# A change to a kernel

A Trainium2 kernel in raw Bass. Each change is traced through the code before it is run; then its result is given, and at the end why.

## The inputs

From the reference program:

~~~python
D_MODEL = 1024
BATCH = 1
SEQ = 512
DEPTH = 2
GRID_W = 64
CTX_LEN = 256
HEAD_DIM = 64
NORM_EPS = 1e-6
NA_HEADS = 8
NA_WIN_ROWS = 8
NA_WIN_COLS = 16
NA_W = NA_HEADS * HEAD_DIM
SW_HEADS = 8
SW_KV_HEADS = 2
SW_WINDOW = 128
SW_BLOCK = 128
SW_QW = SW_HEADS * HEAD_DIM
SW_KVW = SW_KV_HEADS * HEAD_DIM
ROPE_THETA = 10000.0
ROPE_FREQS = HEAD_DIM // 4
CONV_WIDTH = 512
CONV_K = 3
D_FF = -(-8 * D_MODEL // (3 * 256)) * 256
N_BRANCHES = 3
IN_SPLITS = (NA_W, NA_W, NA_W, SW_QW, SW_KVW, SW_KVW, CONV_WIDTH, CONV_WIDTH, CONV_WIDTH, N_BRANCHES * D_MODEL)
N_IN = sum(IN_SPLITS)
kernel_name = "hybrid_dit_natten_swa_shortconv"
_drawn_inputs = setup_inputs
def setup_inputs(seed: int = 0) -> dict:
    key = jax.random.key(seed)
    ks = jax.random.split(key, 20)
    f32 = jnp.float32
    def nrm(k, shape, scale):
        return jax.random.normal(k, shape, f32) * scale
    return {
        "x": nrm(ks[0], (BATCH, SEQ, D_MODEL), 1.0),
        "c": nrm(ks[1], (BATCH, D_MODEL), 1.0),
        "ctx": nrm(ks[2], (BATCH, CTX_LEN, D_MODEL), 1.0),
        "c_ctx": nrm(ks[3], (D_MODEL,), 1.0),
        "w_ada": nrm(ks[4], (DEPTH, D_MODEL, 6 * D_MODEL), 0.5 * D_MODEL ** -0.5),
        "b_ada": nrm(ks[5], (DEPTH, 6 * D_MODEL), 0.02),
        "norm1_g": 1.0 + nrm(ks[6], (DEPTH, D_MODEL), 0.02),
        "norm2_g": 1.0 + nrm(ks[7], (DEPTH, D_MODEL), 0.02),
        "w_in": nrm(ks[8], (DEPTH, D_MODEL, N_IN), D_MODEL ** -0.5),
        "b_gate": nrm(ks[9], (DEPTH, N_BRANCHES * D_MODEL), 0.02),
        "na_rpb": nrm(ks[10], (DEPTH, NA_HEADS, 2 * NA_WIN_ROWS - 1, 2 * NA_WIN_COLS - 1), 0.1),
        "sw_sink": nrm(ks[11], (DEPTH, SW_HEADS), 1.0),
        "conv_w": nrm(ks[12], (DEPTH, CONV_K, CONV_WIDTH), CONV_K ** -0.5),
        "w_br_a": nrm(ks[13], (DEPTH, NA_W, D_MODEL), NA_W ** -0.5),
        "w_br_b": nrm(ks[14], (DEPTH, SW_QW, D_MODEL), SW_QW ** -0.5),
        "w_br_c": nrm(ks[15], (DEPTH, CONV_WIDTH, D_MODEL), CONV_WIDTH ** -0.5),
        "w_o": nrm(ks[16], (DEPTH, D_MODEL, D_MODEL), D_MODEL ** -0.5),
        "w_ffn_up": nrm(ks[17], (DEPTH, D_MODEL, 2 * D_FF), D_MODEL ** -0.5),
        "w_ffn_down": nrm(ks[18], (DEPTH, D_FF, D_MODEL), D_FF ** -0.5),
        "final_norm_g": 1.0 + nrm(ks[19], (D_MODEL,), 0.02),
    }
def setup_inputs(seed=0):
    import zlib
    import numpy as np
    out = dict(_drawn_inputs(seed))
    spreads = {}
    factors = {'norm1_g': 5.477,
     'norm2_g': 26.578,
     'b_gate': 8.0,
     'na_rpb': 64.0,
     'sw_sink': 8.0,
     'final_norm_g': 7.929}
    for name, (base, spread) in spreads.items():
        noise = np.random.default_rng([zlib.crc32(name.encode()), seed]).standard_normal(out[name].shape)
        drawn = base * np.exp(spread * noise) if base else spread * noise
        out[name] = __import__('jax').numpy.asarray(drawn.astype(out[name].dtype))
    for name, factor in factors.items():
        out[name] = (out[name] * factor).astype(out[name].dtype)
    return out
~~~

## The kernel

This version passes the check below. Parts that the changes do not touch are left out, as marked.

~~~python
from contextlib import ExitStack
import concourse.bass as bass
from concourse import mybir
F32 = mybir.dt.float32
F32R = mybir.dt.float32r
ALU = mybir.AluOpType
ACT = mybir.ActivationFunctionType
AX = mybir.AxisListType
P = 128
D_MODEL = 1024
KC = D_MODEL // P
SEQ = 512
CTX = 256
TALL = SEQ + CTX
DEPTH = 2
GRID_W = 64
ROWS = SEQ // GRID_W
HD = 64
NA_HEADS = 8
WIN_ROWS, WIN_COLS = 8, 16
RPB = (2 * WIN_ROWS - 1) * (2 * WIN_COLS - 1)
RPB_W = 2 * WIN_COLS - 1
SW_HEADS = 8
PAIRS = 4
# ... lines 25 to 32 left out
QSCALE = HD ** -0.5
RPB_PAD = 8
SEG = (WIN_ROWS - 1) * RPB_W + 32
CT_QA, CT_KA, CT_VA, CT_QB, CT_KB, CT_VB, CT_X, CT_GB, CT_GC, CT_ZG = 0, 4, 8, 12, 16, 17, 18, 22, 26, 30
V_BADA, V_N1, V_N2, V_BGATE, V_CONV, V_FINAL, V_C, V_CC, V_END = 0, 48, 56, 64, 88, 100, 108, 116, 124
SH1, SC1, G1, SH2, SC2, G2 = range(6)
BAND0, BAND_END, CTX_END, SINK = 128, 512, 768, 768
class Stage:
    def __init__(self, name, layer, trips, blocks, ada, counts):
        self.name, self.layer, self.trips = name, layer, trips
# ... lines 43 to 45 left out
        self.per = len(blocks)
        self.ada = ada
        self.counts = counts
        self.base = {}
    def pos(self, tag):
        return self.tags.index(tag)
# ... lines 52 to 55 left out
    tiles = []
# ... lines 57 to 67 left out
    _, _, width, band, _ = tile
    cols = [(v, BAND_END - width - BAND0 + P * n) for n, v in enumerate(band)]
    cols += [(4, BAND_END - BAND0), (5, BAND_END - BAND0 + P)]
    return [cols[n:n + 2] for n in range(0, len(cols), 2)]
def plan():
    stages = []
    def add(name, layer, trips, blocks=(), ada=None, **counts):
        if ada:
            counts.update(ada_rows_copied=ada[2], ada_cols_done=ada[2], ada_cols_added=ada[2])
        stages.append(Stage(name, layer, trips, list(blocks), ada, counts))
# ... lines 78 to 81 left out
    for l in range(DEPTH):
        nt = len(attention_tiles("A", l))
        ga = sum(len(chunk_groups(t)) for t in attention_tiles("A", l))
# ... lines 85 to 101 stand in the diff
            y_step=3, c_done=1, c_hi=1, c_lo=1)
        add("mergeC", l, 8, with_ada(merge) if ahead else merge, (l + 1, 0, 1) if ahead else None,
# ... lines 104 to 117 left out
    for st in stages:
        st.block = block
        block += st.trips * st.per
        st.base = dict(totals)
# ... lines 122 to 124 left out
def build(nc, x, c, ctx, c_ctx, w_ada, b_ada, norm1_g, norm2_g, w_in, b_gate, rpb, sw_sink, conv_w,
          w_br_a, w_br_b, w_br_c, w_o, w_up, w_down, final_g, ident_in, masks_a, masks_b, rope_in, comb_in,
          out):
    stage_of, stages, totals = plan()
# ... lines 129 to 131 left out
    for st, i, k in blocks:
# ... lines 133 to 135 left out
    for b, (st, i, k) in enumerate(blocks):
# ... lines 137 to 140 left out
    with stack:
        def sb(where, name, shape, dt=F32):
            return where.enter_context(nc.sbuf_tensor(name, shape, dt))
        def sem(name):
            return stack.enter_context(nc.semaphore(name))
        x_t = sb(stack, "x_t", [P, KC, TALL])
        h_hi = sb(stack, "h_hi", [P, KC, TALL], F32R)
        h_lo = sb(stack, "h_lo", [P, KC, TALL], F32R)
# ... lines 149 to 151 left out
        ident = sb(stack, "ident", [P, P])
# ... lines 153 to 175 left out
        with ExitStack() as r:
# ... lines 177 to 185 stand in the diff
                q_lo = sb(r2, "q_lo_t", [P, TALL], F32R)
                k_hi = sb(r2, "k_hi_t", [P, 640 + CTX], F32R)
                k_lo = sb(r2, "k_lo_t", [P, 640 + CTX], F32R)
                v_hi = sb(r2, "v_hi_t", [P, TALL], F32R)
                v_lo = sb(r2, "v_lo_t", [P, TALL], F32R)
# ... lines 191 to 193 left out
                    probs = sb(r3, "probs", [P, 2, 2, 644])
# ... lines 195 to 199 left out
                    v_fm = sb(r3, "v_fm", [P, TALL])
# ... lines 201 to 216 left out
        with ExitStack() as r:
            r.enter_context(nc.sbuf_tensor("under_y", [P, 3 * TALL], F32))
            y_fm = sb(r, "y_fm", [P, KC, SEQ])
            y_tok = sb(r, "y_tok", [P, 2, D_MODEL])
        psum = stack.enter_context(nc.psum_tensor("psum", [P, 8 * 512], F32))
        def bank(n, width=512):
            return psum[:, 512 * n:512 * n + width]
# ... lines 224 to 235 left out
        s_ms = sem("mean_square_step")
# ... lines 237 to 241 left out
        s_rpb = sem("rpb_loaded")
# ... lines 243 to 247 left out
        WI = w_in.rearrange("l (kc p) (ct f) -> l ct p kc f", p=P, f=P)
# ... lines 249 to 256 left out
        def block_source(st, i, k):
            l, name = st.layer, st.name
            slot = w_raw[:, st.slots[k], :]
            def cols(kc):
                return slot[:, 0:kc * P].rearrange("p (kc f) -> p kc f", f=P)
            tag = st.tags[k]
            if st.ada and tag[0] == "a":
                al, first, n = st.ada
# ... lines 265 to 272 stand in the diff
                d = cols(KC // 2)
                first = KC // 2 * int(tag[1])
# ... lines 275 to 298 left out
        def block_at(st, i, k):
            if isinstance(i, int):
                b = st.block + i * st.per + k
                if b >= len(blocks):
                    return None
                return (*blocks[b], b)
            assert k < 2 * st.per
            return (st, i + k // st.per, k % st.per, i * st.per + (st.block + k))
# ... lines 307 to 313 left out
        def passes(eng, st, body, first=0):
            for i in range(first):
                body(i)
            if st.trips > first + 1:
                with eng.Fori(first, st.trips - 1) as i:
                    body(i)
            body(st.trips - 1)
        def at(st, name, i, k):
            return i * st.counts[name] + (st.base.get(name, 0) + k)
        def wait(eng, st, name, i, k=None):
            v = at(st, name, i, st.counts[name] if k is None else k)
            if not (isinstance(v, int) and v <= 0):
                eng.wait_ge(s[name], v)
        def wait_block(eng, st, i, k):
            eng.wait_ge(s_block, block_at(st, i, k)[3] + 1)
        def wait_lo(eng, b):
            if isinstance(b, int) and b < by_vector:
                eng.wait_ge(s_wlov, b + 1)
            else:
                eng.wait_ge(s_wlo, b + 1)
        def slot_distance(blk):
            st, i, k, b = blk
# ... lines 336 to 341 stand in the diff
        def wait_total(eng, st, name):
            v = st.base.get(name, 0)
            if v > 0:
                eng.wait_ge(s[name], v)
        def segs(width):
            return [(0, 0, SEQ)] + ([(1, SEQ, TALL)] if width == TALL else [])
        def width_of(l):
            return TALL if l == 0 else SEQ
        def perm(ap):
            return ap.rearrange("p (r c) -> p c r", c=GRID_W)
        def grid(ap):
            return ap.rearrange("p (c r) -> p c r", r=ROWS)
        def chunk(t, i, k, n=2):
            if isinstance(i, int):
                return t[:, n * i + k, :]
            return t[:, :, :].rearrange("p (c k) t -> p c k t", k=n)[:, i, k, :]
        def x_chunk(i, k, n):
            return chunk(x_t, i, k, n)
        def tile_of(t, i):
            return t[:, i, :]
        pair = tile_of
        def ada_col(l, e, piece, i, k):
# ... lines 364 to 370 left out
        def sink_col(l, e, i):
            return sink[:, l, 4 * e:4 * e + 4].rearrange("p (a b) -> p a b", b=1)[:, i, :]
# ... lines 373 to 396 stand in the diff
                    pieces.append((perm(d[:, 0:SEQ])[:, c0:c0 + P // ROWS, :], grid(src)))
                else:
                    pieces.append((d[:, q0:q0 + P], src))
            return pieces
        block = stack.enter_context(nc.Block())
        @block.sync
        def _(sp):
# ... lines 404 to 425 left out
            def load(blk):
# ... lines 427 to 430 left out
                if not (isinstance(last, int) and last < 0):
                    sp.wait_ge(s_whi, last + 1)
                    wait_lo(sp, last)
                for dst, src in block_source(st, i, k):
                    sp.dma_start(dst, src).then_inc(s_load[st.slots[k]], 16)
            first = stage_of["ada", 0]
# ... lines 437 to 454 stand in the diff
            for n in range(2):
                sp.wait_ge(s_out[n], 16 * (SEQ // P // 2))
        @block.gpsimd
        def _(pool):
# ... lines 459 to 486 left out
            for st in stages:
                if st.name == "out" or (st.name == "down1"):
                    number += 1
                    if st.name == "out":
                        wait(pool, stage_of["split", st.layer], "h_lo_done", 3)
                    else:
                        wait(pool, stage_of["up1", st.layer], "act_lo", HALF_FF - 1)
                    new_sum(number)
# ... lines 495 to 505 stand in the diff
                        ins.then_inc(s["bias_done"], 1)
                    for k in range(st.per):
# ... lines 508 to 524 stand in the diff
                b = block_at(st, i, k)[3]
# ... lines 526 to 540 left out
            def project(*args, **kw):
                for _ in steps(*args, **kw):
                    pass
            def together(*parts):
                for _ in zip(*parts):
                    pass
                for part in parts:
                    for _ in part:
                        pass
# ... lines 550 to 596 left out
            def stage_norm(st, width, number):
# ... lines 598 to 601 left out
                pe.wait_ge(s["sq_added"], sums[before, (number - 1) // 2 if number == 1 else (number - 2) // 2])
# ... lines 603 to 638 stand in the diff
                        if gg >= 2:
# ... lines 640 to 657 stand in the diff
                        if g == len(groups) - 1:
                            ins.then_inc(s["o_done"], 1)
                    turn(0)
# ... lines 661 to 679 stand in the diff
                wait(pe, merge, "mix_done", 7)
                if merge.ada:
                    wait(pe, merge, "ada_cols_added", 7)
            def stage_bkv(st):
# ... lines 684 to 690 stand in the diff
                width = width_of(st.layer)
                def body(i):
                    wait(pe, st, "o_lo", i, 0)
                    project(st, i, 0, 0, h_hi, h_lo, 4, width, last=False)
                    project(st, i, 1, 0, h_hi, h_lo, 4, width, first=False, kc0=4)
                    attention(st, "B", i)
                passes(pe, st, body)
# ... lines 698 to 709 stand in the diff
                    wait(pe, st, "gate_ready", i, 0)
                    project(st, i, st.pos("z"), 0, h_hi, h_lo, KC, width)
# ... lines 712 to 721 left out
                def body(i):
                    wait(pe, st, "c_done", i, 0)
                    for k in range(3):
                        project(st, i, k, 2 * k, h_hi, h_lo, KC, width)
# ... lines 726 to 730 left out
                def body(i):
                    for k in range(2):
                        wait(pe, st, "x_updated", i, k - 1)
                        project(st, i, k, 2 * k, h_hi, h_lo, KC, width,
                                ready=ready if isinstance(i, int) and i == 0 and k == 0 else None)
# ... lines 736 to 772 left out
            for l in range(DEPTH):
# ... lines 774 to 780 stand in the diff
                stage_merge(stage_of["mergeB", l])
                stage_c(stage_of["C", l])
# ... lines 783 to 798 left out
        def _(act):
# ... lines 800 to 810 left out
            def copy(dst, src, scale=1.0):
                return act.activation(dst, src, ACT.Identity, scale=scale)
            warmed = [0]
            def warm(function):
                n = warmed[0]
                warmed[0] += 1
                act.activation(warm_sb[:, n:n + 1], ones[:, 0:1], function)
# ... lines 818 to 852 left out
            def stage_norm(st, width, number, shift):
                root(width, number)
                def body(i):
                    for k in range(2):
                        wait(act, st, "normed", i, k + 1)
                        for e, t0, t1 in segs(width):
                            ins = act.activation(chunk(h_hi, i, k)[:, t0:t1], normed_t[:, k, t0:t1], ACT.Identity,
                                                 bias=ada_col(st.layer, e, shift, i, k))
                        ins.then_inc(s["h_hi_done"], 1)
                passes(act, st, body)
            def qk_hi(pieces, name, scale):
# ... lines 864 to 873 stand in the diff
                        return
# ... lines 875 to 884 stand in the diff
                    groups = chunk_groups(tile)
# ... lines 886 to 892 stand in the diff
                        turned(1)
                    exps(n + 1, 1)
                    if len(groups) > 2:
                        turned(2)
                    g0 += len(groups)
                    wait(act, st, "o_done", i, n + 1)
# ... lines 899 to 921 stand in the diff
# ... lines 922 to 925 left out
            def stage_bkv(st):
# ... lines 927 to 929 left out
                swap_halves(st, 0, bank(2))
                wait(act, st, "rope_step", 0)
# ... lines 932 to 942 stand in the diff
                    split_hi(block_at(st, i, 2))
# ... lines 944 to 988 left out
                def body(i):
                    for k in range(2):
                        copy(chunk(h_hi, i, k)[:, 0:width], chunk(merged, i, k)[:, 0:width])\
                            .then_inc(s["h_hi_done"], 1)
                passes(act, st, body)
            def stage_tiles(st):
                def body(i):
                    half = st.per // 2
                    for k in range(st.per):
                        split_hi(block_at(st, i, k + 2))
                        if st.ada and st.tags[k][0] == "a" and int(st.tags[k][1:]) % 2:
                            ada_rows(st, i, int(st.tags[k][1:]) // 2)
                    if "sq_ready" in st.counts:
                        squares(st, i, 2, "x_updated")
                passes(act, st, body)
            def stage_up(st):
                width = width_of(st.layer)
                warm(ACT.Silu)
                def body(i):
# ... lines 1008 to 1010 left out
                    act.activation(silu_sb[:, 0:width], psum[:, 0:width], ACT.Silu).then_inc(s["silu_done"], 1)
                    split_hi(block_at(st, i, 3))
                    wait(act, st, "act_done", i)
                    copy(tile_of(a_hi, i)[:, 0:width], act_sb[:, 0:width]).then_inc(s["act_hi"], 1)
# ... lines 1015 to 1022 stand in the diff
                stage_merge(stage_of["mergeB", l])
                stage_c(stage_of["C", l])
# ... lines 1025 to 1038 left out
        def _(dve):
            prime(dve, "ada_cols_added", "masked", "o_lo", "mix_done", "mixed", "u_done", "c_done", "x_updated",
                  "act_done", "h_lo_done", "c_lo", "act_lo")
            def rest(dst, src, hi, scale=1.0):
                return dve.scalar_tensor_tensor(dst, src, scale, hi.bitcast(F32), ALU.mult, ALU.subtract)
# ... lines 1044 to 1091 left out
            def stage_norm(st, width, number, which, shift):
                modulation(st, which, (SC1, SC2)[which], (V_N1, V_N2)[which], number)
                inverse(width, number)
                def body(i):
# ... lines 1096 to 1102 left out
                    for k in range(2):
# ... lines 1104 to 1109 left out
                        ins.then_inc(s["h_lo_done"], 1)
                passes(dve, st, body)
            def qk_lo(st, i, his, pieces, name, scale):
                wait(dve, st, name + "_hi", i)
# ... lines 1114 to 1130 stand in the diff
                           .then_inc(s["sunk"], 1)
                        wait(dve, st, "sunk", i, e + 1)
                    if width:
                        if kind == "A":
                            at_ = psum[:, base + BAND_END - width:base + BAND_END]
# ... lines 1136 to 1143 left out
                        dve.tensor_tensor(at_, at_, by, ALU.add).then_inc(s["masked"], 1)
# ... lines 1145 to 1148 left out
                def normalise(n):
# ... lines 1150 to 1152 left out
                    for e in range(2):
                        wait(dve, st, "inv_done", i, 2 * n + e + 1)
                        c0 = BAND_END - tiles[n][2] - BAND0
                        part = probs[:, n % 2, e, c0:CTX_END - BAND0]
                        dve.tensor_scalar(part, part, rinv[:, n % 2, e:e + 1], None, ALU.mult)\
                           .then_inc(s["p_done"], 1)
                if kind == "A":
# ... lines 1160 to 1173 stand in the diff
                    for g in range(1, len(groups)):
                        turned(g)
                    g0 += len(groups)
                    wait(dve, st, "o_hi", i, n + 1)
                    for (dst, src), (hi, _) in zip(out_pieces(br_lo, kind, i, n, tile[0]),
# ... lines 1179 to 1191 stand in the diff
                dve.tensor_tensor(rc[:], src, rope[:, 0, :], ALU.mult).then_inc(s["rope_step"], 1)
                dve.tensor_tensor(rs[:], swap[:], rope[:, 1, :], ALU.mult).then_inc(s["rope_step"], 1)
                wait(dve, st, "rope_step", i, 2)
                dve.tensor_tensor(rc[:], rc[:], rs[:], ALU.add).then_inc(s["rope_step"], 1)
                wait(dve, st, "rope_step", i, 3)
            def stage_bkv(st):
# ... lines 1198 to 1204 stand in the diff
                    rotate(st, i, bank(0))
                    qk_lo(st, i, [(q_hi[:, a:b], None) for a, b in parts],
                          [(q_lo[:, a:b], rc[:] if a == 0 else bank(1, CTX)) for a, b in parts], "q", QSCALE)
                    attention(st, "B", i)
# ... lines 1209 to 1265 left out
                def body(i):
                    for k in range(2):
                        wait(dve, st, "h_hi_done", i, k + 1)
                        rest(chunk(h_lo, i, k)[:, 0:width], chunk(merged, i, k)[:, 0:width],
                             chunk(h_hi, i, k)[:, 0:width]).then_inc(s["h_lo_done"], 1)
# ... lines 1271 to 1284 left out
            def stage_up(st):
# ... lines 1286 to 1295 left out
                passes(dve, st, body)
# ... lines 1297 to 1303 stand in the diff
                stage_merge(stage_of["mergeB", l])
# ... lines 1305 to 1321 left out
    ident = np.eye(P, dtype=np.float32)
# ... lines 1323 to 1338 left out
def kernel(**inputs):
# ... lines 1340 to 1344 left out
    def give(name, a):
        a = np.ascontiguousarray(a)
        arrays[f"in_{name}"] = a
        args.append(nc.dram_tensor(f"in_{name}", a.shape, mybir.dt.from_np(a.dtype), kind="ExternalInput").ap())
# ... lines 1349 to 1360 left out
~~~

## The check

Each version is built for the chip and then run in the instruction-level simulator with its race detector on. The run must end, and the outputs must be finite and agree with the reference within bounds. A version can fail by a data race, a semaphore race, a deadlock, NaN or inf, wrong values, a read of memory that it has not written, or a refusal by the build. The simulator fills memory that was never written with NaN and refuses most reads of bytes that still belong to an earlier tile.

## Change 1, to the kernel above

~~~diff
--- before.py
+++ after.py
@@ -85,17 +85,21 @@
         gb = sum(len(chunk_groups(t)) for t in attention_tiles("B", l))
         now, ahead = l == 0, l + 1 < DEPTH
         add("norm1", l, 4, normed=2, h_hi_done=2, h_lo_done=2)
-        att = dict(q_hi=1, q_lo=1, scores_done=2 * nt, max_done=2 * nt, exp_done=2 * nt,
+        att = dict(scores_done=2 * nt, max_done=2 * nt, exp_done=2 * nt,
                    masked=8, inv_done=2 * nt, p_done=2 * nt, o_done=nt, o_hi=nt, o_lo=nt)
-        add("A", l, PAIRS, [("q", 2), ("k", 0), ("v", 1)], k_hi=1, k_lo=1, v_copied=1, vt_done=1,
-            v_hi=1, v_lo=1, bias_done=1, pt_done=ga, pt_hi=ga, pt_lo=ga, **att)
+        qkv = [("q", 2), ("k", 0), ("v", 1)]
+        made = dict(q_hi=1, q_lo=1, k_hi=1, k_lo=1, v_copied=1)
+        used = dict(vt_done=1, v_hi=1, v_lo=1, bias_done=1, pt_done=ga, pt_hi=ga, pt_lo=ga, **att)
+        add("A0", l, 1, qkv, **made)
+        add("A", l, PAIRS - 1, qkv, **made, **used)
+        add("Az", l, 1, **used)
         merge = [("z", 0), ("m", 1)]
         add("mergeA", l, 8, with_ada(merge) if now else merge, (l, ADA_FIRST, 1) if now else None,
             gate_ready=1, mix_done=1)
         add("Bkv", l, 1, [("k", 0), ("v", 1)], k_hi=1, k_lo=1, v_copied=1, vt_done=1, v_hi=1,
             v_lo=1, swapped=1, rope_step=3)
         add("B", l, PAIRS, [("q0", 0), ("q1", 1)], pt_done=gb, pt_hi=gb, pt_lo=gb, swapped=1, rope_step=3,
-            sunk=2, **att)
+            sunk=2, q_hi=1, q_lo=1, **att)
         add("mergeB", l, 8, with_ada(merge) if now else merge, (l, ADA_FIRST + 8, 1) if now else None,
             gate_ready=1, mix_done=1, mixed=1)
         add("C", l, 4, [("x", 2), ("c", 0), ("b", 1)], cx_copied=1, u_done=1,
@@ -177,9 +181,12 @@
             br_hi = sb(r, "br_hi", [P, PAIRS, TALL], F32R)
             br_lo = sb(r, "br_lo", [P, PAIRS, TALL], F32R)
             with ExitStack() as r2:
-                rpb_back = sb(r2, "rpb_back", [P, NA_HEADS, SEG])
-                rpb_seg = sb(r2, "rpb_seg", [P, NA_HEADS, 256])
-                bias = sb(r2, "bias", [P, 3, 2, 2 * P])
+                rpb_seg = sb(r2, "rpb_seg", [P, NA_HEADS, SEG])
+                v_fm_a = sb(r2, "v_fm_a", [P, TALL])
+                with ExitStack() as r3:
+                    rpb_back = sb(r3, "rpb_back", [P, NA_HEADS, SEG])
+                with ExitStack() as r3:
+                    bias = sb(r3, "bias", [P, 3, 2, 2 * P])
             merged = sb(r, "merged", [P, KC, TALL])
             with ExitStack() as r2:
                 q_hi = sb(r2, "q_hi_t", [P, TALL], F32R)
@@ -265,8 +272,8 @@
                 unit, half = int(tag[1:]) // 2, int(tag[1:]) % 2
                 return [(slot.rearrange("p (kc f) -> p kc f", f=ADA_W),
                          WADA[al, i * n + (first + unit), :, 4 * half:4 * half + 4])]
-            if name == "A":
-                return [(cols(KC), WI[l, i + dict(q=CT_QA, k=CT_KA, v=CT_VA)[tag]])]
+            if name in ("A0", "A"):
+                return [(cols(KC), WI[l, i + dict(q=CT_QA, k=CT_KA, v=CT_VA)[tag] + (1 if name == "A" else 0)])]
             if name == "Bkv":
                 return [(cols(KC), WI[l, dict(k=CT_KB, v=CT_VB)[tag]])]
             if name == "B":
@@ -336,6 +343,11 @@
             return distance[b] if isinstance(b, int) else distance[st.block + st.per + k]
         def h_ready(st):
             return lambda eng, kc: wait(eng, st, "h_lo_done", kc // 2, kc % 2 + 1)
+        def wait_before(eng, st, name, i):
+            if name in st.counts:
+                wait(eng, st, name, i, 0)
+            else:
+                wait_total(eng, st, name)
         def prime(eng, *names):
             for name in names:
                 eng.sem_inc(s[name], PRIMED[name])
@@ -373,24 +385,28 @@
         def rpb_runs(i, e):
             seg = rpb_seg[:, :, :].rearrange("p (i e) w -> p i e w", e=2)[:, i, e, :]
             return bass.AP(seg.tensor, seg.offset, [list(seg.ap[0]), [1, 32], [RPB_W, ROWS]])
-        def q_pieces_a(dst, width):
-            out_ = [(grid(dst[:, 0:SEQ]), perm(bank(0)))]
-            return out_ + ([(dst[:, SEQ:TALL], bank(1, CTX))] if width == TALL else [])
+        def score_base(kind, e):
+            return 768 + 512 * e if kind == "A" else 1024 * (1 + e)
+        def turn_bank(kind, g):
+            return (6, 4 if kind == "A" else 0)[g % 2]
+        def out_bank(kind, n):
+            return (7, 5 if kind == "A" else 1)[n % 2]
+        def q_pieces_a(dst, width, b):
+            out_ = [(grid(dst[:, 0:SEQ]), perm(bank(b)))]
+            return out_ + ([(dst[:, SEQ:TALL], bank(b + 1, CTX))] if width == TALL else [])
         def k_pieces_a(dst):
             src = perm(bank(2))
             return [(grid(dst[:, 64:64 + SEQ]), src), (grid(dst[:, 0:64]), src[:, 56:64, :]),
                     (grid(dst[:, 576:640]), src[:, 0:8, :]), (dst[:, 640:640 + CTX], bank(3, CTX))]
-        def v_pieces(kind):
-            if kind == "B":
-                return [(v_fm[:, :], psum[:, 2048:2048 + TALL])]
-            src = perm(bank(4))
-            return [(grid(v_fm[:, 64:SEQ]), src[:, 0:56, :]), (grid(v_fm[:, 0:64]), src[:, 56:64, :]),
-                    (v_fm[:, SEQ:TALL], bank(5, CTX))]
+        def v_pieces_a():
+            src = perm(bank(0))
+            return [(grid(v_fm_a[:, 64:SEQ]), src[:, 0:56, :]), (grid(v_fm_a[:, 0:64]), src[:, 56:64, :]),
+                    (v_fm_a[:, SEQ:TALL], bank(1, CTX))]
         def out_pieces(dst, kind, i, n, q0):
             pieces = []
             for e in range(2):
                 part = slice(HD * e, HD * e + HD)
-                src = bank((7, 1)[n % 2])[part, P * e:P * e + P]
+                src = bank(out_bank(kind, n))[part, P * e:P * e + P]
                 d = dst[part, i, :]
                 if kind == "A" and q0 < SEQ:
                     c0 = q0 // ROWS
@@ -437,18 +453,18 @@
             load(block_at(first, 0, 0))
             load(block_at(first, 0, 1))
             for st in stages:
-                if st.name == "A":
-                    wait_total(sp, st, "masked")
-                    wait(sp, stage_of["norm1", st.layer], "h_lo_done", 3)
-                    for h in range(NA_HEADS):
-                        off = RPB_PAD + (st.layer * NA_HEADS + h) * RPB - 8
-                        src = bass.AP(rpb.tensor, off, [[1, P // ROWS], [RPB_W, ROWS], [1, SEG]])
-                        sp.dma_start(rpb_back[:, h, :], src).then_inc(s_rpb, 16)
                 def body(i, st=st):
                     for k in range(st.per):
                         load(block_at(st, i, k + 2))
                 if st.per:
                     passes(sp, st, body)
+                if st.name == "A0":
+                    wait_total(sp, st, "masked")
+                    wait(sp, stage_of["norm1", st.layer], "h_lo_done", 0, 1)
+                    for h in range(NA_HEADS):
+                        off = RPB_PAD + (st.layer * NA_HEADS + h) * RPB - 8
+                        src = bass.AP(rpb.tensor, off, [[1, P // ROWS], [RPB_W, ROWS], [1, SEG]])
+                        sp.dma_start(rpb_back[:, h, :], src).then_inc(s_rpb, 16)
             for t in range(SEQ // P):
                 sp.wait_ge(s_ytok, t + 1)
                 sp.dma_start(out[0, t * P:(t + 1) * P, :], y_tok[:, t % 2, :]).then_inc(s_out[t % 2], 16)
@@ -495,11 +511,12 @@
                 if st.name == "load":
                     add_squares(st, 0, 8)
                 def body(i, st=st):
-                    if st.name == "A":
+                    if st.name in ("A", "Az"):
+                        pair_ = i if st.name == "A" else PAIRS - 1
                         wait(pool, st, "masked", i, 0)
                         for v in range(3):
                             for e in range(2):
-                                run = rpb_runs(i, e)
+                                run = rpb_runs(pair_, e)
                                 ins = pool.tensor_tensor(
                                     bias[:, v, e, :].rearrange("p (b r) -> p b r", r=8), run,
                                     mask_a[:, v, :].rearrange("p (b r) -> p b r", r=8), ALU.add)
@@ -508,17 +525,16 @@
                         split_lo(block_at(st, i, k + 2))
                     if st.name in ("out", "down1"):
                         add_squares(st, i, 2)
-                if st.name == "A":
+                if st.per or st.name == "Az":
+                    passes(pool, st, body)
+                if st.name == "A0":
                     pool.wait_ge(s_const, 16 * CONSTS)
                     pool.wait_ge(s_rpb, 16 * NA_HEADS * (st.layer + 1))
-                    wait(pool, stage_of["norm1", st.layer], "h_lo_done", 3)
                     back = rpb_back[:, :, :]
-                    pool.tensor_copy(rpb_seg[:, :, 0:SEG],
+                    pool.tensor_copy(rpb_seg[:, :, :],
                                      bass.AP(back.tensor, back.offset + SEG - 1,
                                              [list(back.ap[0]), [SEG, NA_HEADS], [-1, SEG]])).then_inc(s_rpbf, 1)
                     pool.wait_ge(s_rpbf, st.layer + 1)
-                if st.per:
-                    passes(pool, st, body)
         @block.tensor
         def _(pe):
             def steps(st, i, k, dst, rhs_hi, rhs_lo, nk, width, first=True, last=True, kc0=0, ready=None):
@@ -603,36 +619,54 @@
                 for _, t0, t1 in segs(width):
                     ins = pe.matmul(psum[:, t0:t1], ones[:], ssum[:, t0:t1], start=True, stop=True)
                 ins.then_inc(s_sumsq, 1)
-            def stage_v(st, i):
-                wait(pe, st, "v_copied", i)
+            def values_turn(st, i, v_fm_, b):
+                wait_before_next(st, i)
                 for t in range(6):
-                    ins = pe.transpose(psum[:, 6 * 512 + t * P:6 * 512 + (t + 1) * P], v_fm[:, t * P:(t + 1) * P],
+                    ins = pe.transpose(psum[:, b * 512 + t * P:b * 512 + (t + 1) * P], v_fm_[:, t * P:(t + 1) * P],
                                        ident[:])
                 ins.then_inc(s["vt_done"], 1)
-            def attention(st, kind, i):
+            def wait_before_next(st, i):
+                if st.name == "Bkv":
+                    wait(pe, st, "v_copied", i)
+                else:
+                    wait_before(pe, st, "v_copied", i)
+            def attention(st, kind, i, ahead=None, tail=None):
                 tiles = attention_tiles(kind, st.layer)
+                N = len(tiles)
                 def scores(n):
                     q0, k0, width, _, _ = tiles[n]
                     for e in range(2):
-                        base = 1024 * (1 + e)
+                        base = score_base(kind, e)
                         rows_ = slice(HD * e, HD * e + HD)
                         if n > 0:
                             wait(pe, st, "exp_done", i, 2 * (n - 1) + e + 1)
-                        for m, (q, kk) in enumerate(((q_hi, k_hi), (q_hi, k_lo), (q_lo, k_hi))):
-                            if width:
-                                pe.matmul(psum[:, base + BAND_END - width:base + BAND_END],
-                                          q[rows_, q0:q0 + P], kk[rows_, k0:k0 + width],
-                                          start=m == 0, stop=m == 2)
-                            ins = pe.matmul(psum[:, base + BAND_END:base + CTX_END], q[rows_, q0:q0 + P],
-                                            kk[rows_, 640:640 + CTX], start=m == 0, stop=m == 2)
+                        for first, keys, count in ((BAND_END - width, k0, width), (BAND_END, 640, CTX)):
+                            for m, (q, kk) in enumerate(((q_hi, k_hi), (q_hi, k_lo), (q_lo, k_hi))):
+                                if count:
+                                    ins = pe.matmul(psum[:, base + first:base + first + count],
+                                                    q[rows_, q0:q0 + P], kk[rows_, keys:keys + count],
+                                                    start=m == 0, stop=m == 2)
                         ins.then_inc(s["scores_done"], 1)
-                wait(pe, st, "q_lo", i)
+                def fill(part, count):
+                    for _ in range(count if part else 0):
+                        next(part, None)
+                share = [KC * (n + 1) // (N - 1) - KC * n // (N - 1) for n in range(N - 1)][::-1] + [0]
+                if kind == "A":
+                    wait_before(pe, st, "q_lo", i)
+                    wait_before(pe, st, "k_lo", i)
+                else:
+                    wait(pe, st, "q_lo", i)
                 scores(0)
+                if kind == "A":
+                    values_turn(st, i, v_fm_a, 0)
                 g0 = 0
                 for n, tile in enumerate(tiles):
-                    if n + 1 < len(tiles):
+                    if n + 1 < N:
                         scores(n + 1)
                     groups = chunk_groups(tile)
+                    if n == 0 and kind == "A":
+                        wait(pe, st, "v_lo", i)
+                    fill(ahead, max(share[n] - 1, 0))
                     wait(pe, st, "p_done", i, 2 * n + 2)
                     def turn(g):
                         gg = g0 + g
@@ -640,18 +674,19 @@
                             wait(pe, st, "pt_lo", i, gg - 1)
                         for m, (_, col) in enumerate(groups[g]):
                             for e in range(2):
-                                ins = pe.transpose(bank((6, 0)[gg % 2])[:, (2 * m + e) * P:(2 * m + e + 1) * P],
-                                                   probs[:, n % 2, e, col:col + P], ident[:])
+                                ins = pe.transpose(
+                                    bank(turn_bank(kind, gg))[:, (2 * m + e) * P:(2 * m + e + 1) * P],
+                                    probs[:, n % 2, e, col:col + P], ident[:])
                         ins.then_inc(s["pt_done"], 1)
                     def values(g):
                         gg = g0 + g
                         wait(pe, st, "pt_lo", i, gg + 1)
-                        if g == 0 and n >= 2:
-                            wait(pe, st, "o_lo", i, n - 1)
+                        if g == 0:
+                            wait(pe, st, "o_lo", i, max(n - 1, 0))
                         for m, (v, _) in enumerate(groups[g]):
                             cols = slice(2 * m * P, 2 * m * P + 2 * P)
                             for w, (vv, pp) in enumerate(((v_hi, pt_hi), (v_hi, pt_lo), (v_lo, pt_hi))):
-                                ins = pe.matmul(bank((7, 1)[n % 2], 2 * P), vv[:, v * P:(v + 1) * P],
+                                ins = pe.matmul(bank(out_bank(kind, n), 2 * P), vv[:, v * P:(v + 1) * P],
                                                 pp[:, gg % 2, cols],
                                                 start=g == 0 and m == 0 and w == 0,
                                                 stop=g == len(groups) - 1 and m == len(groups[g]) - 1 and w == 2)
@@ -661,19 +696,27 @@
                     for g in range(len(groups)):
                         if g + 1 < len(groups):
                             turn(g + 1)
+                        if g == 0:
+                            fill(ahead, min(share[n], 1))
+                        if n == N - 1:
+                            fill(tail, KC // 2 if g == 0 else 2)
                         values(g)
+                    if n == N - 1:
+                        fill(tail, KC)
                     g0 += len(groups)
+            def stage_a0(st):
+                width = width_of(st.layer)
+                ready = h_ready(stage_of["norm1", st.layer])
+                pe.wait_ge(s_ms, 2 * st.layer + 1)
+                together(*[steps(st, 0, st.pos(tag), b, h_hi, h_lo, KC, w, ready=ready)
+                           for tag, b, w in (("q", 4, width), ("k", 2, TALL), ("v", 0, TALL))])
             def stage_a(st):
                 width = width_of(st.layer)
-                wait(pe, stage_of["norm1", st.layer], "h_lo_done", 3)
-                def body(i):
-                    wait(pe, st, "o_lo", i, 0)
-                    for k, w in enumerate((width, TALL, TALL)):
-                        project(st, i, k, 2 * k, h_hi, h_lo, KC, w)
-                    stage_v(st, i)
-                    wait(pe, st, "k_lo", i)
-                    wait(pe, st, "v_lo", i)
-                    attention(st, "A", i)
+                def body(i):
+                    attention(st, "A", i, ahead=steps(st, i, st.pos("q"), 0, h_hi, h_lo, KC, width),
+                              tail=steps(st, i, st.pos("k"), 2, h_hi, h_lo, KC, TALL))
+                    wait(pe, st, "q_lo", i)
+                    project(st, i, st.pos("v"), 0, h_hi, h_lo, KC, TALL)
                 passes(pe, st, body)
             def after_merge(name, l):
                 merge = stage_of[name, l]
@@ -684,7 +727,7 @@
                 after_merge("mergeA", st.layer)
                 project(st, 0, 0, 2, h_hi, h_lo, KC, TALL)
                 project(st, 0, 1, 4, h_hi, h_lo, KC, TALL)
-                stage_v(st, 0)
+                values_turn(st, 0, v_fm, 6)
                 wait(pe, st, "k_lo", 0)
                 wait(pe, st, "v_lo", 0)
             def stage_b(st):
@@ -698,12 +741,9 @@
             def stage_merge(st):
                 width = width_of(st.layer)
                 kind = st.name[5]
-                prev = stage_of["C" if kind == "C" else kind, st.layer]
-                name = "c_lo" if kind == "C" else "o_lo"
-                if kind == "C":
-                    wait(pe, prev, "c_lo", 3)
-                else:
-                    wait(pe, prev, "o_lo", 3)
+                prev, done = {"A": ("Az", "o_lo"), "B": ("B", "o_lo"), "C": ("C", "c_lo")}[kind]
+                prev = stage_of[prev, st.layer]
+                wait(pe, prev, done, prev.trips - 1)
                 def body(i):
                     if st.ada:
                         ada_half(st, i, 0)
@@ -774,7 +814,9 @@
                 if l == 0:
                     stage_ada(stage_of["ada", l])
                 stage_norm(stage_of["norm1", l], TALL, 2 * l + 1)
+                stage_a0(stage_of["A0", l])
                 stage_a(stage_of["A", l])
+                attention(stage_of["Az", l], "A", 0)
                 stage_merge(stage_of["mergeA", l])
                 stage_bkv(stage_of["Bkv", l])
                 stage_b(stage_of["B", l])
@@ -864,10 +906,10 @@
                 for dst, src in pieces:
                     ins = copy(dst, src, scale)
                 ins.then_inc(s[name], 1)
-            def stage_vt(st, i):
+            def values_hi(st, i, b):
                 wait(act, st, "vt_done", i)
-                copy(v_hi[:], psum[:, 6 * 512:6 * 512 + TALL]).then_inc(s["v_hi"], 1)
-            def attention(st, kind, i):
+                copy(v_hi[:], psum[:, b * 512:b * 512 + TALL]).then_inc(s["v_hi"], 1)
+            def attention(st, kind, i, first_done=None, before_last=None):
                 tiles = attention_tiles(kind, st.layer)
                 def exps(n, e):
                     if n >= len(tiles):
@@ -875,10 +917,12 @@
                     wait(act, st, "max_done", i, 2 * n + e + 1)
                     c0, c1 = BAND_END - tiles[n][2], SINK + (kind == "B")
                     act.activation(probs[:, n % 2, e, c0 - BAND0:c1 - BAND0],
-                                   psum[:, 1024 * (1 + e) + c0:1024 * (1 + e) + c1], ACT.Exp,
+                                   psum[:, score_base(kind, e) + c0:score_base(kind, e) + c1], ACT.Exp,
                                    bias=nmax[:, n % 2, e:e + 1],
                                    accum_out=rsum[:, n % 2, e:e + 1]).then_inc(s["exp_done"], 1)
                 exps(0, 0)
+                if kind == "A":
+                    values_hi(st, i, 0)
                 exps(0, 1)
                 g0 = 0
                 for n, tile in enumerate(tiles):
@@ -886,7 +930,9 @@
                     def turned(g):
                         wait(act, st, "pt_done", i, g0 + g + 1)
                         w = 2 * P * len(groups[g])
-                        copy(pt_hi[:, (g0 + g) % 2, 0:w], bank((6, 0)[(g0 + g) % 2], w)).then_inc(s["pt_hi"], 1)
+                        copy(pt_hi[:, (g0 + g) % 2, 0:w], bank(turn_bank(kind, g0 + g), w)).then_inc(s["pt_hi"], 1)
+                    if n == len(tiles) - 1 and before_last:
+                        before_last()
                     turned(0)
                     exps(n + 1, 0)
                     if len(groups) > 1:
@@ -899,23 +945,35 @@
                     for dst, src in out_pieces(br_hi, kind, i, n, tile[0]):
                         ins = copy(dst, src)
                     ins.then_inc(s["o_hi"], 1)
+                    if n == 0 and first_done:
+                        first_done()
+            def v_out(st, i):
+                wait_block(act, st, i, st.pos("v"))
+                for dst, src in v_pieces_a():
+                    ins = copy(dst, src)
+                ins.then_inc(s["v_copied"], 1)
+            def stage_a0(st):
+                wait(act, stage_of["norm1", st.layer], "h_lo_done", 3)
+                wait_block(act, st, 0, st.pos("q"))
+                qk_hi(q_pieces_a(q_hi, width_of(st.layer), 4), "q_hi", QSCALE)
+                wait_block(act, st, 0, st.pos("k"))
+                qk_hi(k_pieces_a(k_hi), "k_hi", 1.0)
+                v_out(st, 0)
+                split_hi(block_at(st, 0, 3))
+                split_hi(block_at(st, 0, 4))
             def stage_a(st):
                 width = width_of(st.layer)
-                wait(act, stage_of["norm1", st.layer], "h_lo_done", 3)
-                def body(i):
-                    split_hi(block_at(st, i, 2))
-                    wait_block(act, st, i, 0)
-                    qk_hi(q_pieces_a(q_hi, width), "q_hi", QSCALE)
+                def body(i):
+                    def next_q():
+                        wait_block(act, st, i, st.pos("q"))
+                        qk_hi(q_pieces_a(q_hi, width, 0), "q_hi", QSCALE)
+                    attention(st, "A", i, lambda: split_hi(block_at(st, i, 2)), next_q)
+                    wait_block(act, st, i, st.pos("k"))
+                    qk_hi(k_pieces_a(k_hi), "k_hi", 1.0)
                     split_hi(block_at(st, i, 3))
-                    wait_block(act, st, i, 1)
-                    qk_hi(k_pieces_a(k_hi), "k_hi", 1.0)
-                    wait_block(act, st, i, 2)
-                    for dst, src in v_pieces("A"):
-                        ins = copy(dst, src)
-                    ins.then_inc(s["v_copied"], 1)
+                    v_out(st, i)
                     split_hi(block_at(st, i, 4))
-                    stage_vt(st, i)
-                    attention(st, "A", i)
+                warm(ACT.Exp)
                 passes(act, st, body)
             def swap_halves(st, i, src):
                 for e in range(2):
@@ -932,11 +990,9 @@
                 qk_hi([(k_hi[:, 0:SEQ], rc[:]), (k_hi[:, 640:640 + CTX], bank(3, CTX))], "k_hi", 1.0)
                 wait_block(act, st, 0, 1)
                 wait(act, st, "k_lo", 0)
-                for dst, src in v_pieces("B"):
-                    ins = copy(dst, src)
-                ins.then_inc(s["v_copied"], 1)
+                copy(v_fm[:, :], psum[:, 2048:2048 + TALL]).then_inc(s["v_copied"], 1)
                 split_hi(block_at(st, 0, 3))
-                stage_vt(st, 0)
+                values_hi(st, 0, 6)
             def stage_b(st):
                 width = width_of(st.layer)
                 def body(i):
@@ -1015,8 +1071,11 @@
                 passes(act, st, body)
             stage_ada(stage_of["ada", 0])
             for l in range(DEPTH):
+                split_hi(block_at(stage_of["A0", l], 0, 2))
                 stage_norm(stage_of["norm1", l], TALL, 2 * l + 1, SH1)
+                stage_a0(stage_of["A0", l])
                 stage_a(stage_of["A", l])
+                attention(stage_of["Az", l], "A", 0)
                 stage_merge(stage_of["mergeA", l])
                 stage_bkv(stage_of["Bkv", l])
                 stage_b(stage_of["B", l])
@@ -1114,17 +1173,17 @@
                 for (dst, src), (hi, _) in zip(pieces, his):
                     ins = rest(dst, src, hi, scale)
                 ins.then_inc(s[name + "_lo"], 1)
-            def stage_vt(st, i):
+            def values_lo(st, i, b):
                 wait(dve, st, "v_hi", i)
-                rest(v_lo[:], psum[:, 6 * 512:6 * 512 + TALL], v_hi[:]).then_inc(s["v_lo"], 1)
-            def attention(st, kind, i):
+                rest(v_lo[:], psum[:, b * 512:b * 512 + TALL], v_hi[:]).then_inc(s["v_lo"], 1)
+            def attention(st, kind, i, before_last=None):
                 tiles = attention_tiles(kind, st.layer)
                 marks = [0]
                 def front(n, e):
                     if n >= len(tiles):
                         return
                     q0, _, width, band, variant = tiles[n]
-                    base = 1024 * (1 + e)
+                    base = score_base(kind, e)
                     wait(dve, st, "scores_done", i, 2 * n + e + 1)
                     if kind == "B" and n == 0:
                         dve.tensor_copy(psum[:, base + SINK:base + SINK + 1], sink_col(st.layer, e, i))\
@@ -1160,14 +1219,18 @@
                     wait(dve, st, "bias_done", i)
                 front(0, 0)
                 front(0, 1)
+                if kind == "A":
+                    values_lo(st, i, 0)
                 g0 = 0
                 for n, tile in enumerate(tiles):
                     groups = chunk_groups(tile)
                     def turned(g):
                         wait(dve, st, "pt_hi", i, g0 + g + 1)
                         par, w = (g0 + g) % 2, 2 * P * len(groups[g])
-                        rest(pt_lo[:, par, 0:w], bank((6, 0)[par], w), pt_hi[:, par, 0:w]).then_inc(s["pt_lo"], 1)
+                        rest(pt_lo[:, par, 0:w], bank(turn_bank(kind, par), w), pt_hi[:, par, 0:w]).then_inc(s["pt_lo"], 1)
                     normalise(n)
+                    if n == len(tiles) - 1 and before_last:
+                        before_last()
                     front(n + 1, 0)
                     turned(0)
                     front(n + 1, 1)
@@ -1179,13 +1242,16 @@
                                                    out_pieces(br_hi, kind, i, n, tile[0])):
                         ins = rest(dst, src, hi)
                     ins.then_inc(s["o_lo"], 1)
+            def stage_a0(st):
+                width = width_of(st.layer)
+                qk_lo(st, 0, q_pieces_a(q_hi, width, 4), q_pieces_a(q_lo, width, 4), "q", QSCALE)
+                qk_lo(st, 0, k_pieces_a(k_hi), k_pieces_a(k_lo), "k", 1.0)
             def stage_a(st):
                 width = width_of(st.layer)
                 def body(i):
-                    qk_lo(st, i, q_pieces_a(q_hi, width), q_pieces_a(q_lo, width), "q", QSCALE)
+                    attention(st, "A", i, lambda: qk_lo(st, i, q_pieces_a(q_hi, width, 0),
+                                                        q_pieces_a(q_lo, width, 0), "q", QSCALE))
                     qk_lo(st, i, k_pieces_a(k_hi), k_pieces_a(k_lo), "k", 1.0)
-                    stage_vt(st, i)
-                    attention(st, "A", i)
                 passes(dve, st, body)
             def rotate(st, i, src):
                 wait(dve, st, "swapped", i)
@@ -1198,7 +1264,7 @@
                 rotate(st, 0, bank(2))
                 qk_lo(st, 0, [(k_hi[:, 0:SEQ], None), (k_hi[:, 640:640 + CTX], None)],
                       [(k_lo[:, 0:SEQ], rc[:]), (k_lo[:, 640:640 + CTX], bank(3, CTX))], "k", 1.0)
-                stage_vt(st, 0)
+                values_lo(st, 0, 6)
             def stage_b(st):
                 parts = [(0, SEQ)] + ([(SEQ, TALL)] if st.layer == 0 else [])
                 def body(i):
@@ -1297,7 +1363,9 @@
             stage_ada(stage_of["ada", 0])
             for l in range(DEPTH):
                 stage_norm(stage_of["norm1", l], TALL, 2 * l + 1, 0, SH1)
+                stage_a0(stage_of["A0", l])
                 stage_a(stage_of["A", l])
+                attention(stage_of["Az", l], "A", 0)
                 stage_merge(stage_of["mergeA", l])
                 stage_bkv(stage_of["Bkv", l])
                 stage_b(stage_of["B", l])
~~~

### Trace

**Step 1. The hunks in order.**
- plan(): A is split into A0 (1 trip, three blocks, `made`), A (PAIRS-1 = 3 trips) and Az (1 trip, no blocks, `used`). B takes its own `q_hi=1, q_lo=1`.
- SBUF: `rpb_seg` narrows to SEG. `v_fm_a` is new. `rpb_back` and `bias` share bytes.
- block_source: A weights are indexed `i + ... + 1`, A0 weights `i`.
- `wait_before` is new.
- Helpers: `score_base`, `turn_bank`, `out_bank`, `v_pieces_a`. `out_pieces` changes its source bank.
- SP: the rpb loads move after A0's block loads.
- Pool: bias in A and Az, with `pair_`. The reversal moves after A0's splits.
- PE: `values_turn`, the score order, `ahead` (q), `tail` (k), then v. stage_a0 is new, and stage_merge waits on Az.
- ACT and DVE: hooks for the next q, `v_out`, stage_a0, and `attention(stage_of["Az", l], "A", 0)`.

**Step 2. SBUF sizes.** SEG = 7*31+32 = 249. `rpb_seg` takes 8*249*4 = 7968 bytes and `v_fm_a` 3072. The shared part is the larger of 7968 and 6144. The sum is 19008 bytes, under `merged`, which overlays it with 24576. `rpb_runs` reaches 31 + 7*31 = 248, inside 249. The space closes.

**Step 3. Does `bias` overwrite `rpb_back` too early?** Pool does `tensor_copy(rpb_seg...)...then_inc(s_rpbf, 1)`, waits `s_rpbf`, and only then runs A's bias adds. In layer 1 SP waits `wait_total(sp, st, "masked")` before it reloads. Closed by those waits.

**Step 4. PSUM of A scores.** With a band of 256 columns, the width of `bias`, head 0 uses 768+256 = 1024 to 1536 (bank 2) and head 1 uses 1536 to 2048 (bank 3). Do band and context, now in one bank, clear each other's bits? The Trainium skill's page on PSUM says that a first matmul clears the written-bits of the whole bank. The new loop finishes all three m of the band before the context starts, so no open partial sum is lost. The two heads use different row tiles but different banks. Closed.

**Step 5. Banks 0 and 1.** The A0 v projection lands there. ACT copies it to `v_fm_a` and increments `v_copied`. PE waits for that through `wait_before`, then transposes into bank 0 and half of bank 1. ACT waits `vt_done` and makes v_hi; DVE makes v_lo. PE does `wait(pe, st, "v_lo", i)` before `fill(ahead, ...)` writes q there. After attention it waits `q_lo` before v is projected there. Closed.

**Step 6. Banks 2 and 3 for the k tail.** It is filled only at n == N-1, after `wait(pe, st, "p_done", i, 2 * n + 2)`. That follows inv_done and exp_done of both heads, so the last scores have been read. The next pair's scores(0) waits `k_lo`. Closed.

**Step 7. Are q_hi and q_lo overwritten under the last scores?** scores(N-1) is issued at iteration N-2, before the final piece of `ahead`. ACT waits for that block, and the skill's TensorE page says matmuls complete in program order. q_lo follows the q_hi wait. Closed.

**Step 8. Fill counts.** For N = 6, share is 2, 2, 1, 2, 1, 0. For N = 4 it is 3, 3, 2, 0. Each sums to 8, and `max(share-1,0)` plus `min(share,1)` consumes exactly that. Whether the eighth `next` also emits the block increment depends on the body of `steps`, which is left out. No verdict is drawn from it.

**Step 9. Turn and output banks.** A uses 6/4 and 7/5. A0's q in banks 4 and 5 was read before `q_lo`. Every `values` waits `pt_lo` gg+1, so the next pair's first two turns are safe. For n = 0 and n = 1, `max(n - 1, 0)` = 0 waits for all earlier `o_lo`. For n = 2 it waits for tile 0. Closed.

**Step 10. Weight and wait order.** A0 splits A blocks 0 and 1. A body i splits v after tile 0, the following q after k_hi, and the following k after v_out. At i = 0, q and k were ready from A0. At the last turn of pair i, DVE's wait for q_hi needs ACT's wait for block q, and PE issued that block at tile N-2. Within the printed waits no cycle shows.

**Step 11. Counts across A0, A and Az.** A0 contributes one q_lo, so A i = 0 waits its base, i = 1 base+1, i = 2 base+2. Az has no `q_lo` in counts, so `wait_before` takes `wait_total`, the fourth. v_copied and k_lo behave alike. `bias_done` and `masked` have three trips in A and one in Az. Closed.

**Step 12. Which pair does each indexed access name?** Weights: A0 loads pair 0, A i = 0, 1, 2 loads pairs 1, 2, 3. Attention in A handles pairs 0, 1, 2, and Az handles pair 3. Pool translates this with `pair_ = i if st.name == "A" else PAIRS - 1`, so Az gets rpb pair 3.

The output goes through `out_pieces(br_hi, kind, i, n, tile[0])` and the `br_lo` counterpart, where `d = dst[part, i, :]` has no translation. All three engines call `attention(stage_of["Az", l], "A", 0)`, so i = 0. Trips give:
- A i = 0 writes br[:, 0, :].
- A i = 1 writes br[:, 1, :].
- A i = 2 writes br[:, 2, :].
- Az writes br[:, 0, :] again, now with pair 3.

Nothing in attention A writes br[:, 3, :], in either half. Pair 0's result is lost.

**Step 13. What does mergeA then read?** `br_hi` and `br_lo` have PAIRS = 4 chunks for the four 128-row chunks of the branch weight (NA_W = 512). The merge projection contracts over all four. For attention's results it waits only `o_lo` of Az, which arrives, so no hang hides this. In layer 0 chunk 3 has had no writer under this name. `br_hi` is the first allocation of its region, so chunk 3 starts at byte 9216 there. An earlier overlay on those bytes would be declared in lines left out; `under_y` protects exactly 9216 bytes, which fits scratch ending just before chunk 3. If no earlier alias wrote them, the bytes hold the simulator's NaN fill. If an alias did write them, the values are finite and wrong.

**Step 14. Could a race come first?** The second write of br[:, 0] comes from the same ACT and DVE streams, after pair 2's `o_hi`/`o_lo`. mergeA's read is behind Az's `o_lo`. No unordered pair is seen there.

**Step 15. Weighing.** The bank reshuffle and the prefetch close on the printed waits. The certain fault on every schedule is the untranslated output index in Az: pair 3 lands in slot 0 and slot 3 stays unfilled. In layer 0 the first consumer is mergeA, whose matmuls read unfilled F32R bytes. The forecast is NaN on the way, with finite wrong values as the alternative if older data lies there, and an outright report of the unwritten read as another.

Verdict before the run: it produces NaN or inf (chance of passing: 3 in 100).

### Result

The version read memory that it had not written, or went out of bounds.

~~~text
RuntimeError: Attempt to read data for sbuf tensor br_hi (id: 34) accessed memory that's potentially conflicting with
  - tok (line 147, 
~~~

## Trying a fix

Steps 12 and 13 found this fault: `br_hi` (id 34) is read in its unfilled chunk 3, whose bytes still belong to `tok`. Line 147 is only `sb`'s allocation line; the message is cut there. A repair must give Az pair 3 in both output halves.

~~~diff
--- before.py
+++ after.py
@@ -943,5 +943,6 @@
                     g0 += len(groups)
                     wait(act, st, "o_done", i, n + 1)
-                    for dst, src in out_pieces(br_hi, kind, i, n, tile[0]):
+                    pair_ = PAIRS - 1 if st.name == "Az" else i
+                    for dst, src in out_pieces(br_hi, kind, pair_, n, tile[0]):
                         ins = copy(dst, src)
                     ins.then_inc(s["o_hi"], 1)
@@ -1239,6 +1240,7 @@
                     g0 += len(groups)
                     wait(dve, st, "o_hi", i, n + 1)
-                    for (dst, src), (hi, _) in zip(out_pieces(br_lo, kind, i, n, tile[0]),
-                                                   out_pieces(br_hi, kind, i, n, tile[0])):
+                    pair_ = PAIRS - 1 if st.name == "Az" else i
+                    for (dst, src), (hi, _) in zip(out_pieces(br_lo, kind, pair_, n, tile[0]),
+                                                   out_pieces(br_hi, kind, pair_, n, tile[0])):
                         ins = rest(dst, src, hi)
                     ins.then_inc(s["o_lo"], 1)
~~~

Az now writes chunk 3 of `br_hi` and `br_lo`, and pair 0 keeps chunk 0, so mergeA reads four filled chunks. Semaphore indices still use i = 0 of Az, so no count or space total moves. If the refused read is mergeA's, the waits of layer 0's attention A have already been satisfied once. The remaining risk is a later race, or a wrong value in the prefetch that the stop hid; the printed waits make that the smaller chance. Chance of passing: 83 in 100.

The patched version passed the check.

The run confirms the cure: with Az's results in chunk 3 of both halves, the refused read is gone and no further fault stops the check; the patched version was not run on a chip. It adds no wait and gives up no part of the change, prefetch included. The two hunks were tested together, so neither is proven alone. That mergeA makes the refused read is inferred: the part of the message that is shown names no reader, and the lines of `stage_merge` that read `br_hi` are left out. No other printed place needs mending: Pool already translates the pair, and `sink_col` serves only kind B.

## Why change 1 failed

The deciding rule comes from the check: most reads of bytes that still belong to an earlier tensor are refused. Before the change stage A ran all `PAIRS` trips, so its index was the pair and every chunk was written before mergeA read it. By the code a chip would be harmed too: pair 0's result is lost and stale data is multiplied as pair 3. Not run.

The trace in hindsight. The cause was right, but the outcome ranked first was not. Step 12 decided it by listing which chunk each trip writes; step 13 named mergeA as the reader, which fits the run.

Step 15 is false in "The forecast is NaN on the way": the read was refused, the alternative it placed last.

Step 13 guessed at left-out allocations. Its "scratch ending just before chunk 3" is false for `tok`: with the chunks before it written, the conflict shows `tok` reaching past byte 9216 of `br_hi`. That settles its open doubt whether an earlier alias lies there. Its "If an alias did write them, the values are finite and wrong", which step 15 repeats as its second outcome, is false under this check: an alias leads to a refused read and not to finite values.

Step 8 left the block increment to the unprinted body of `steps`, and step 10 covers only printed waits. The patched version keeps both arrangements and passes, so neither hid a fault that the check reports.

To carry over. When a trip of a loop is peeled into a stage of its own whose index starts again at 0, trace every use of that index that names data, such as weights, bias, output slot or sink column, to the true trip; the semaphore counts keep the new stage's own index. For an output slot left without a writer, look at what its bytes held before: where they still belong to an earlier tensor, expect a refused read.
